# A change to a kernel

A Trainium2 kernel in raw Bass. Each change is traced through the code before it is run; then its result is given, and at the end why.

## The inputs

From the reference program:

~~~python
D_MODEL = 1024
BATCH = 1
SEQ = 512
DEPTH = 1
CHUNK = 64
MIX_WIDTH = D_MODEL
LRU_WIDTH = MIX_WIDTH // 2
ATT_WIDTH = MIX_WIDTH - LRU_WIDTH
LRU_BLOCKS = 8
LRU_BLOCK_W = LRU_WIDTH // LRU_BLOCKS
CONV_W = 4
LRU_C = 8.0
ATT_HEADS = 8
ATT_HEAD_DIM = ATT_WIDTH // ATT_HEADS
Q_BLOCK = 128
D_FF = -(-8 * D_MODEL // (3 * 256)) * 256
IN_COLS = 2 * LRU_WIDTH + 3 * ATT_WIDTH
EPS = 1e-6
CONV_WIDTH = D_MODEL // 2
CONV_GROUPS = 8
CONV_K = 3
ATTN_HEADS = 8
HEAD_DIM = 64
ATTN_WIDTH = ATTN_HEADS * HEAD_DIM
N_BRANCH = 2
FFN_HIDDEN = 2816
FFN_CONV_K = 3
IN_SPLITS = (CONV_WIDTH, CONV_WIDTH, CONV_WIDTH, ATTN_WIDTH, ATTN_WIDTH, ATTN_WIDTH, ATTN_HEADS, N_BRANCH * D_MODEL)
IN_WIDTH = sum(IN_SPLITS)
_drawn_inputs = setup_inputs
def setup_inputs(seed=0):
    out = dict(first_inputs(seed))
    for name, value in second_inputs(seed + 1).items():
        if name != "x":
            out[name + "_2"] = value
    return out
def setup_inputs(seed=0):
    import zlib
    import numpy as np
    out = dict(_drawn_inputs(seed))
    spreads = {}
    factors = {'b_rg': 8.0,
     'b_ig': 8.0,
     'norm_mix_g_2': 2.859,
     'b_gate_2': 8.0,
     'norm_ffn_g_2': 12.461,
     'norm_f_g_2': 7.704}
    for name, (base, spread) in spreads.items():
        noise = np.random.default_rng([zlib.crc32(name.encode()), seed]).standard_normal(out[name].shape)
        drawn = base * np.exp(spread * noise) if base else spread * noise
        out[name] = __import__('jax').numpy.asarray(drawn.astype(out[name].dtype))
    for name, factor in factors.items():
        out[name] = (out[name] * factor).astype(out[name].dtype)
    return out
~~~

## The kernel

This version passes the check below. Parts that the changes do not touch are left out, as marked.

~~~python
from contextlib import ExitStack
import concourse.bass as bass
from concourse import mybir
F32 = mybir.dt.float32
F32R = mybir.dt.float32r
BF16 = mybir.dt.bfloat16
ALU = mybir.AluOpType
ACT = mybir.ActivationFunctionType
P = 128
TOKENS = 512
D = 1024
DC = D // P
TB = TOKENS // P
WIDTH = 512
WC = WIDTH // P
HEADS = 8
HD = WIDTH // HEADS
FF = 2816
FC = FF // P
# ... lines 20 to 22 left out
SLAB = 2048
COLS_A = SLAB // DC
# ... lines 25 to 30 stand in the diff
ROWS = [("norm_mix", 8), ("norm_ffn", 8), ("norm_final", 8), ("conv_w", 16), ("conv_b", 4), ("b_rg", 4),
        ("b_ig", 4), ("lru_lambda", 4), ("norm_lru_out", 4), ("norm_att_out", 4), ("norm_mix_g_2", 8),
# ... lines 33 to 39 left out
NROWS = _n
LRU_HEAD = 0
# ... lines 42 to 49 stand in the diff
    for j in range(n // COLS_A):
        _add(w, "A", 0, DC, c0 + j * COLS_A, COLS_A)
    return first
def _down(w):
    first = len(SLABS)
# ... lines 55 to 60 stand in the diff
S_Q = _cols_a("w_in", 2 * WIDTH, WIDTH)
S_K = _cols_a("w_in", 3 * WIDTH, WIDTH)
S_V = _add("w_in", "B", 0, ROWS_B, 4 * WIDTH, WIDTH)
_add("w_in", "B", ROWS_B, ROWS_B, 4 * WIDTH, WIDTH)
S_OUT_LRU = _add("w_out", "B", 0, WC, 0, WIDTH)
_add("w_out", "B", 0, WC, WIDTH, WIDTH)
S_OUT_ATT = _add("w_out", "B", WC, WC, 0, WIDTH)
_add("w_out", "B", WC, WC, WIDTH, WIDTH)
S_FFN = len(SLABS)
# ... lines 70 to 76 stand in the diff
S_F2 = _add("w_in_2", "A", 0, DC, F_AT, P)
S_V2 = _add("w_in_2", "B", 0, ROWS_B, 5 * WIDTH, WIDTH)
_add("w_in_2", "B", ROWS_B, ROWS_B, 5 * WIDTH, WIDTH)
S_CC = _cols_a("w_in_2", WIDTH, WIDTH)
# ... lines 81 to 89 left out
S_UP = len(SLABS)
# ... lines 91 to 93 left out
S_DOWN2 = _down("w_down_2")
N_SLABS = len(SLABS)
DOWN_SLABS = (N_SLABS - S_DOWN2) // 2
GROUP = []
# ... lines 98 to 104 stand in the diff
    return q + 1 - (WC if q >= C_M2 else 0)
def bank_of(g):
# ... lines 107 to 117 left out
def freed(g):
    s = GROUP.index(g)
    if S_LG <= s < S_Q:
        return "lg_ready", 2 * (s - S_LG + 1)
# ... lines 122 to 128 stand in the diff
        return "gate_pre", DC + 2 * (s - S_GA + 1)
    if S_O2 <= s < S_UP:
        return "src_ready", src_count(C_UP2 + 2 * (s - S_O2) + 1)
    if S_UP <= s < S_DOWN2:
# ... lines 133 to 136 left out
C_MIX, C_LRU, C_ATT, C_FFN, C_MIX2, C_Z2, C_O2, C_M2, C_UP2 = 0, 8, 12, 16, 24, 32, 36, 40, 48
N_MIX, N_LRU, N_ATT, N_FFN, N_FINAL, N_MIX2, N_FFN2 = range(7)
# ... lines 139 to 142 left out
def two_blocks(nc, t, out):
    with ExitStack() as ctx:
        def sb(name, shape, dt=F32, where=None):
            return (where or ctx).enter_context(nc.sbuf_tensor(name, shape, dt))
        def sem(name):
            return ctx.enter_context(nc.semaphore(name))
        xT = sb("xT", [P, DC, TOKENS])
        raw = sb("raw", [P, 2, SLAB])
        w_hi = sb("w_hi", [P, 2, SLAB], F32R)
        w_lo = sb("w_lo", [P, 2, SLAB], F32R)
        tmp = sb("tmp", [P, 6, TOKENS])
# ... lines 154 to 166 left out
        f_bias = sb("f_bias", [HEADS, 1])
        eps = sb("eps", [P, 2])
# ... lines 169 to 179 stand in the diff
        soft_hi = sb("soft_hi", [P, 2, CAUSAL], F32R, inner)
        inner.close()
        lg = sb("lg", [P, WC, TOKENS], F32, scope)
        xc = sb("xc", [P, WC, TOKENS], F32, scope)
# ... lines 184 to 234 left out
        act_scope.close()
        psum = ctx.enter_context(nc.psum_tensor("psum", [P, 8, TOKENS], F32))
        x_in = [sem(f"x_in{b}") for b in range(TB)]
# ... lines 238 to 243 stand in the diff
        row_read = sem("row_read")
        par_done, par_ready = sem("par_done"), sem("par_ready")
# ... lines 246 to 248 left out
        w_hi_ready, w_lo_ready = sem("w_hi_ready"), sem("w_lo_ready")
        slab_done = sem("slab_done")
        evicted = sem("evicted")
        src_ready = sem("src_ready")
        act_hi_ready, act_lo_ready = sem("act_hi_ready"), sem("act_lo_ready")
# ... lines 254 to 265 left out
        soft_hi_ready, soft_lo_ready = sem("soft_hi_ready"), sem("soft_lo_ready")
        suffix_done, att_ready, pv_done = sem("suffix_done"), sem("att_ready"), sem("pv_done")
# ... lines 268 to 273 stand in the diff
        f_parts = sem("f_parts")
# ... lines 275 to 284 left out
        def col(name, j, n=P):
# ... lines 286 to 303 stand in the diff
                sp.dma_start(xin[:, b, :], x_rows[:, b, :]).then_inc(x_in[b], 16)
            load_slab(1)
            r = 0
            for name, n in ROWS[1:]:
                src = t[name]
# ... lines 309 to 311 left out
                sp.dma_start(rows[r:r + n, :], flat.rearrange("(r c) -> r c", c=P)).then_inc(row_in, 16)
                r += n
            taps = t["conv_ffn_w_2"][0].rearrange("k (c p) -> (k c) p", p=P)
            for j in range(2):
                sp.dma_start(tap_rows[:, j, :], taps[j * TAP_ROWS:(j + 1) * TAP_ROWS, :]).then_inc(row_in, 16)
            sp.dma_start(f_bias[:, :], t["b_f_2"].rearrange("a h -> h a")).then_inc(row_in, 16)
            load_slab(2)
            sp.wait_ge(bd_zeroed, 1)
            for g, name in enumerate(("w_rg", "w_ig")):
                for e in range(2):
                    src = t[name][0].rearrange("(c e) i o -> e i c o", e=2)
                    sp.dma_start(gate_bd[64 * e:64 * e + 64, g, :, 64 * e:64 * e + 64], src[e]).then_inc(bd_in, 16)
            for s in range(3, S_FFN):
                load_slab(s)
# ... lines 326 to 332 stand in the diff
                load_slab(S_UP + 1, i)
            for s in range(S_DOWN2, N_SLABS):
                load_slab(s)
                if s == S_DOWN2 + 2:
                    sp.wait_ge(slab_done, S_DOWN2)
                    sp.dma_start(gain_out[:, :], t["norm_f_g_2"].rearrange("(a d) -> a d", a=1).broadcast_to([P, D])).then_inc(gain_in, 16)
            out_rows = out[0].rearrange("(b p) d -> p b d", p=P)
            for b in range(TB):
                sp.wait_ge(xn_scaled, b + 1)
                sp.wait_ge(xn_out, b + 1)
                sp.dma_start(out_rows[:, b, :], xnat[:, b, :]).then_inc(stored, 16)
            sp.wait_ge(stored, 16 * TB)
        @block.gpsimd
        def _(pool):
# ... lines 347 to 367 left out
            g.tensor_copy(ident_bf[:], ident[:]).then_inc(const_bf, 1)
# ... lines 369 to 376 stand in the diff
                        if c == 0:
# ... lines 378 to 390 left out
        def _(act):
            A = nc.scalar.activation
            state = {"sq": 0}
            def split_w(s, i=None, last=False):
                if s >= N_SLABS:
# ... lines 396 to 405 stand in the diff
                    act.wait_ge(sq_summed, n - 1)
                A(sq[:, n % 2], src, ACT.Square, scale=scale).then_inc(sq_ready, 1)
                state["sq"] += 1
            def split_act(q, hi, src, gain, free=None):
                act.wait_ge(src_ready, src_count(q))
                if free is not None:
                    act.wait_ge(slab_done, free)
                A(hi, src, ACT.Copy, scale=gain).then_inc(act_hi_ready, 1)
# ... lines 414 to 419 left out
            A(par[:, 0:FIRST_ROWS], psum[:, 7, 0:FIRST_ROWS], ACT.Copy).then_inc(par_ready, 1)
# ... lines 421 to 428 left out
            A(par[:, FIRST_ROWS:], psum[:, 7, FIRST_ROWS:NROWS + 2 * TAP_ROWS], ACT.Copy).then_inc(par_ready, 1)
# ... lines 430 to 468 left out
            def att_operand(c):
                act.wait_ge(src_ready, C_ATT + c + 1)
# ... lines 471 to 495 left out
            for s in range(S_OUT_LRU, S_FFN):
# ... lines 497 to 499 left out
                if s >= S_OUT_ATT:
                    for c in range(4 * (s - S_OUT_ATT), 4 * (s - S_OUT_ATT) + 4):
                        split_act(C_FFN + c, act_hi[:, c], xT[:, c], col("norm_ffn", c), S_OUT_ATT if c < WC else S_FFN)
# ... lines 503 to 530 stand in the diff
            root(N_FINAL, psum[:, b + 2])
            n_gate = 0
            for s in range(S_K2, S_OA2 - 1):
                split_w(s + 2)
# ... lines 535 to 542 left out
                if S_CC <= s < S_CC + HEADS:
                    h = s - S_CC
                    act.wait_ge(negf_done, h + 1)
                    A(neg_f[:, h], psum[:, bank_of(GROUP[s]) + 3], ACT.Copy).then_inc(negf_ready, 1)
                if S_GC <= s < S_OC2 or S_GA <= s < S_OA2 - 1:
                    for j in range(2):
                        m = n_gate % DC
                        dst = gc[:, m] if n_gate < DC else ga[:, m]
                        act.wait_ge(gate_pre, n_gate + 1)
                        A(dst, tmp[:, n_gate % 4], ACT.Sigmoid, bias=col("b_gate_2", n_gate)).then_inc(gate_ready, 1)
# ... lines 553 to 556 left out
            def exps(h):
                for n, i in enumerate(QUERY_ORDER):
                    act.wait_ge(s_max, TB * h + n + 1)
                    part = probs[:, h % 2, QUERY_AT[i]:QUERY_AT[i] + P * (i + 1)]
                    k = 4 * (h % 2) + i
                    A(part, part, ACT.Exp, bias=small[:, 16 + k:17 + k], scale=-1.0, accum_out=small[:, 32 + k:33 + k]).then_inc(p_exp, 1)
# ... lines 563 to 608 left out
            def square_rows(n):
                b, half = n % TB, n // TB
# ... lines 611 to 621 left out
            for n in range(TB + 2):
# ... lines 623 to 628 left out
                if n >= 2:
# ... lines 630 to 632 left out
                    A(xnat[:, b, 0:WIDTH], xnat[:, b, 0:WIDTH], ACT.Copy, scale=small[:, 52 + b:53 + b]).then_inc(xn_scaled, 1)
        @block.vector
        def _(dve):
            V = nc.vector
            steps = {"n": 0, "evicted": 0}
            def mark(ins):
                steps["n"] += 1
                ins.then_inc(dve_step, 1)
            def settle():
                if steps["n"]:
                    dve.wait_ge(dve_step, steps["n"])
                if steps["evicted"]:
                    dve.wait_ge(evicted, steps["evicted"])
# ... lines 646 to 648 left out
            def split_w(s, i=None):
                if s >= N_SLABS:
                    return
# ... lines 652 to 658 stand in the diff
                if gain is None:
                    ins = V.tensor_tensor(lo, src, hi.bitcast(F32), ALU.subtract)
                else:
                    ins = V.scalar_tensor_tensor(lo, src, gain, hi.bitcast(F32), ALU.mult, ALU.subtract)
                ins.then_inc(act_lo_ready, 1)
            def finished(s, i=None):
                dve.wait_ge(slab_done, s + 1 + (0 if i is None else 2 * i))
            def bank(s, m):
                return psum[:, bank_of(GROUP[s]) + m]
# ... lines 668 to 675 left out
            for c in range(DC):
                dve.wait_ge(x_turned, c + 1)
                V.tensor_copy(xT[:, c], psum[:, c]).then_inc(src_ready, 1)
# ... lines 679 to 686 left out
                mark(V.tensor_tensor(gain_both[:, :], par[:, AT["norm_final"]:AT["norm_final"] + DC],
                                     par[:, AT["norm_mix_g_2"]:AT["norm_mix_g_2"] + DC], ALU.mult))
# ... lines 689 to 797 left out
            for h in range(HEADS):
# ... lines 799 to 801 left out
                if h > EARLY_HEAD and early_part(h - 1) and early_part(h - 1)[1]:
                    m = early_part(h - 1)[0]
                    dve.wait_ge(early_done, m + 1)
                    V.tensor_tensor(xT[:, m], psum[:, 1], xT[:, m], ALU.add).then_inc(early_read, 1)
# ... lines 806 to 826 left out
            for s in (S_OUT_ATT, S_OUT_ATT + 1):
                finished(s)
                for m in range(4):
# ... lines 830 to 833 left out
                    V.tensor_tensor(xT[:, c], xT[:, c], tmp[:, m % 2], ALU.add).then_inc(src_ready, 1)
                    dve.wait_ge(src_ready, src_count(C_FFN + c))
                    if m:
                        split_act(C_FFN + c - 1, act_hi[:, c - 1], act_lo[:, c - 1], xT[:, c - 1], col("norm_ffn", c - 1))
# ... lines 838 to 879 stand in the diff
            V.tensor_tensor(R(N_MIX2), bank(S_K2, 3), R(N_MIX2), ALU.add).then_inc(ms2_ready, 1)
# ... lines 881 to 883 left out
            for s in range(S_K2, S_OA2 - 1):
                finished(s)
                c0 = (s - S_K2) % 2 * 2 if s < S_V2 else (s - S_CC) % 2 * 2
                if s == S_F2:
                    free(V.tensor_tensor(fsum[:, 0], psum[0:HEADS, bank_of(GROUP[s])], rstd[0:HEADS, RSTD_AT[N_MIX2]], ALU.mult))
                    settle()
                    V.tensor_scalar(fsum[:, 0], fsum[:, 0], f_bias[:, 0:1], None, ALU.add).then_inc(f_pre, 1)
# ... lines 891 to 941 left out
                        mark(V.scalar_tensor_tensor(xT[:, c], xT[:, c], col("norm_final", c), R(N_FINAL), ALU.mult, ALU.mult))
# ... lines 943 to 967 left out
            def largest(h):
# ... lines 969 to 971 left out
                at = 16 + 4 * (h % 2)
# ... lines 973 to 979 left out
            def normalise(h):
                at = 32 + 4 * (h % 2)
                for n, i in enumerate(QUERY_ORDER):
# ... lines 983 to 985 left out
                    part = probs[:, h % 2, QUERY_AT[i]:QUERY_AT[i] + P * (i + 1)]
# ... lines 987 to 1017 left out
            for s in range(S_O2, S_UP):
                finished(s)
                for j in range(2):
                    c = 2 * (s - S_O2) + j
                    V.tensor_tensor(xT[:, c], bank(s, j), xT[:, c], ALU.add).then_inc(src_ready, 1)
                split_w(s + 2)
                dve.wait_ge(src_ready, src_count(C_UP2 + c))
# ... lines 1025 to 1027 left out
            with dve.Fori(0, FFN_STEPS) as i:
                for side in range(2):
                    own, to = (0, 2) if side == 0 else (4, 0)
                    finished(S_UP + side, i)
                    for j in range(2):
                        V.tensor_tensor(tmp[:, own + j], bank(S_UP + side, j), R(N_FFN2), ALU.mult).then_inc(up_scaled, 1)
                    if side == 0:
                        split_w(S_UP + 2, i)
                    for j in range(2):
                        dve.wait_ge(up_scaled, 4 * i + (2 * side + j + 1))
                        dve.wait_ge(up_tap, 4 * i + (2 * side + j + 1))
                        V.scalar_tensor_tensor(tmp[:, to + j, 1:], tmp[:, own + j, 0:TOKENS - 1],
                                               tap_col(1, 2 * i + (side * FC + j)), tmp[:, to + j, 1:],
                                               ALU.mult, ALU.add).then_inc(up_mid, 1)
                    for j in range(2):
                        dve.wait_ge(up_mid, 4 * i + (2 * side + j + 1))
                        V.scalar_tensor_tensor(tmp[:, to + j, 2:], tmp[:, own + j, 0:TOKENS - 2],
                                               tap_col(0, 2 * i + (side * FC + j)), tmp[:, to + j, 2:],
                                               ALU.mult, ALU.add).then_inc(up_conv, 1)
                for j in range(2):
                    dve.wait_ge(up_conv, 4 * i + (j + 3))
                    dve.wait_ge(up_silu, 2 * i + (j + 1))
                    V.tensor_tensor(tmp[:, j], tmp[:, j], tmp[:, 2 + j], ALU.mult).then_inc(up_hidden, 1)
# ... lines 1051 to 1062 stand in the diff
                V.tensor_tensor(part, bank(s, b), part, ALU.add).then_inc(xn_sum, 1)
            for s in range(S_DOWN2, N_SLABS - 2):
                finished(s)
                if s == S_DOWN2 + DOWN_SLABS - 1:
# ... lines 1067 to 1081 left out
            for n in range(TB + 2):
# ... lines 1083 to 1085 left out
                if 0 <= n - 1 < TB:
                    b = n - 1
                    dve.wait_ge(xn_sq, TB + b + 1)
                    V.tensor_tensor(small[:, 48 + b:49 + b], small[:, 8 + b:9 + b], small[:, 8 + TB + b:9 + TB + b], ALU.add).then_inc(xn_mean, 1)
                if n >= 2:
# ... lines 1091 to 1095 left out
                    part = xnat[:, b, WIDTH:D]
# ... lines 1097 to 1099 left out
        def _(pe):
            mm = nc.tensor.matmul
            sems = {"evicted": evicted, "lg_ready": lg_ready, "ffn_gate": ffn_gate, "ffn_up": ffn_up,
# ... lines 1103 to 1111 left out
            def wait_w(s, i=None):
                pe.wait_ge(w_lo_ready, s + 1 + (0 if i is None else 2 * i))
            def product(dst, stationary, moving, first, last):
                mm(dst, stationary[0], moving[0], start=first, stop=False)
                mm(dst, stationary[0], moving[1], start=False, stop=False)
                return mm(dst, stationary[1], moving[0], start=False, stop=last)
            def w_part(s, k, c0, n):
                at = k * SLABS[s][5] + c0
# ... lines 1120 to 1133 stand in the diff
                wait_banks(GROUP[s])
                b = bank_of(GROUP[s])
                if q is not None:
                    pe.wait_ge(act_lo_ready, q + WC)
# ... lines 1138 to 1142 left out
                ins.then_inc(slab_done, 1)
            def slab_v(s, part, before=lambda k: None):
# ... lines 1145 to 1153 left out
                ins.then_inc(slab_done, 1)
            def sum_squares(r, bank):
                pe.wait_ge(sq_summed, SQ_DONE[r])
                mm(psum[:, bank], ones[:], acc[:, r % 2], start=True, stop=True).then_inc(ssq_done, 1)
# ... lines 1158 to 1207 left out
            def values(h, weights, v_rows, bank):
                p = HD * (h % 2)
                for kb in range(TB):
                    n = TOKENS - kb * P
                    ins = mm(psum[p:p + HD, bank, kb * P:TOKENS], v_rows[:, kb, h * HD:(h + 1) * HD],
                             weights[:, h % 2, KEY_AT[kb]:KEY_AT[kb] + n], start=kb == 0, stop=kb == TB - 1,
                             skip_group_check=True)
                return ins
            def scores_kq(h):
                for kb in (1, 3, 0, 2):
# ... lines 1218 to 1220 left out
                    dst = columns(h, KEY_AT[kb], n)
                    mm(dst, head_rows(kT, h, kb * P, P), head_rows(qT, h, kb * P, n), start=kb != 3, stop=False,
                       skip_group_check=True)
                    ins = mm(dst[:, 0:P], ident_bf[:], mask_kq[:], start=False, stop=True, skip_group_check=True)
                ins.then_inc(z_done, 1)
            def suffix(h):
                pairs = [(kb, jb) for kb in (0, 1, 3, 2) for jb in range(kb, TB)]
                def part(kb, jb, source, kind):
                    n = TOKENS - jb * P
                    weights = neg_tri if jb == kb else neg_ones
                    return mm(columns(h, KEY_AT[kb] + (jb - kb) * P, n), weights[:].bitcast(F32) if kind == F32 else weights[:],
                              source[:, h % 2, KEY_AT[jb]:KEY_AT[jb] + n], start=False, stop=True, skip_group_check=True)
# ... lines 1233 to 1264 left out
            ins.then_inc(slab_done, 1)
            suffix(0)
            wait_freed(GROUP[S_V])
            for h in range(1, HEADS):
# ... lines 1269 to 1275 left out
                if early_part(h):
                    m, k0 = early_part(h)
# ... lines 1278 to 1281 left out
                    pe.wait_ge(act_lo_ready, C_LRU + (WC if m else k0 + 2))
# ... lines 1283 to 1289 left out
            pe.wait_ge(src_ready, C_ATT + WC)
            sum_squares(N_ATT, 0)
            pe.wait_ge(early_read, EARLY)
# ... lines 1293 to 1299 stand in the diff
                wait_banks(GROUP[s0 + 1])
                slab_a(s0 + 1)
                with pe.Fori(1, FFN_STEPS) as i:
                    for j in range(2):
                        name, _ = freed(GROUP[s0 + j])
# ... lines 1305 to 1310 stand in the diff
                    if part == 0:
                        wait_banks(GROUP[s])
                    b = bank_of(GROUP[s])
# ... lines 1314 to 1325 stand in the diff
                        for m in range(TB):
                            for k in range(SLABS[s][3]):
                                n = SLABS[s][2] + k
                                ins = product(psum[:, b + m], (hid_hi[:, n, m * P:(m + 1) * P], hid_lo[:, n, m * P:(m + 1) * P]),
                                              w_part(s, k, 0, WIDTH), False, n == FC - 1)
                            ins.then_inc(rows_done, 1)
# ... lines 1332 to 1338 stand in the diff
                if S_OC2 <= s < S_GA:
# ... lines 1340 to 1346 stand in the diff
                if s == S_Q2:
# ... lines 1348 to 1353 left out
                if S_CC <= s < S_CC + HEADS:
# ... lines 1355 to 1362 left out
                    mm(psum[:, bank_of(GROUP[s]) + 3], row, f_split[:, 1], start=False, stop=True).then_inc(negf_done, 1)
            def scores_qk(h):
                for i in QUERY_ORDER:
# ... lines 1366 to 1368 left out
                    dst = columns(h, QUERY_AT[i], n)
                    mm(dst, head_rows(q2, h, i * P, P), head_rows(k2, h, 0, n), start=i != 0, stop=False,
                       skip_group_check=True)
# ... lines 1372 to 1419 left out
            pe.wait_ge(act_lo_ready, C_O2 + WC)
# ... lines 1421 to 1423 left out
            ins.then_inc(slab_done, 1)
# ... lines 1425 to 1428 left out
            def turn_x(s):
# ... lines 1430 to 1432 left out
                if k == 0:
                    wait_freed(GROUP[S_DOWN2 - 1])
                else:
                    pe.wait_ge(xn_ready, 1)
                for tb in range(2):
                    for c in range(DC):
                        ins = nc.tensor.transpose(psum[:, 2 * tb + c // 4, (c % 4) * P:(c % 4 + 1) * P],
# ... lines 1440 to 1446 stand in the diff
         "conv_ffn_w_2", "w_down_2", "norm_f_g_2"]
# ... lines 1448 to 1461 left out
~~~

## The check

Each version is built for the chip and then run in the instruction-level simulator with its race detector on. The run must end, and the outputs must be finite and agree with the reference within bounds. A version can fail by a data race, a semaphore race, a deadlock, NaN or inf, wrong values, a read of memory that it has not written, or a refusal by the build. The simulator fills memory that was never written with NaN and refuses most reads of bytes that still belong to an earlier tile.

## Change 1, to the kernel above

~~~diff
--- before.py
+++ after.py
@@ -25,6 +25,8 @@
 ROWS_B = SLAB // WIDTH
 FFN_STEPS = FF // COLS_A
 CAUSAL = sum(TOKENS - P * b for b in range(TB))
+HALF = TOKENS // 2
+KH = FC // 2
 KEY_AT = [512, 128, 1024, 0]
 QUERY_AT = [896, 1024, 512, 0]
 QUERY_ORDER = [3, 2, 0, 1]
@@ -42,8 +44,10 @@
 EARLY, EARLY_HEAD = 2, 3
 TAP_ROWS = 3 * 2 * FC // 2
 SLABS = []
-def _add(w, kind, k0, nk, c0, nc_):
+HOME = []
+def _add(w, kind, k0, nk, c0, nc_, home=None):
     SLABS.append((w, kind, k0, nk, c0, nc_))
+    HOME.append(home or ("raw", sum(h[0] == "raw" for h in HOME), 0))
     return len(SLABS) - 1
 def _cols_a(w, c0, n):
     first = len(SLABS)
@@ -55,6 +59,23 @@
     for half in range(2):
         for k0 in range(0, FC, ROWS_B):
             _add(w, "B", k0, min(ROWS_B, FC - k0), half * WIDTH, WIDTH)
+    return first
+SUBS = [(0, 4), (4, 4), (8, 3)]
+PRODUCTS = [("x", 0, (0, 0), (0, 0)),
+            ("x", 1, (0, 1), (0, 1)),
+            ("raw", 0, (1, 0), (1, 0)),
+            ("x", 2, (1, 1), (0, 0)),
+            ("y", 0, (1, 1), (1, 0)),
+            ("y", 1, (0, 1), (0, 1)),
+            ("x", 3, (1, 0), (1, 1))]
+N_PARTS = len(PRODUCTS) * len(SUBS)
+PRODUCT_BANK = [4, 6, 4, 0, 6, 2, 0]
+MIX2_ORDER = [4, 5, 6, 7, 0, 1, 2, 3]
+def _seven(w):
+    first = len(SLABS)
+    for place, stage, (kh, nh), _ in PRODUCTS:
+        for j, (k0, nk) in enumerate(SUBS):
+            _add(w, "B", kh * KH + k0, nk, nh * WIDTH, WIDTH, (place, j, stage) if place != "raw" else None)
     return first
 S_LX = _cols_a("w_in", 0, WIDTH)
 S_LG = _cols_a("w_in", WIDTH, WIDTH)
@@ -70,7 +91,7 @@
 for _i in range(FFN_STEPS):
     _add("w_ffn_in", "A", 0, DC, _i * COLS_A, COLS_A)
     _add("w_ffn_in", "A", 0, DC, FF + _i * COLS_A, COLS_A)
-S_DOWN = _down("w_ffn_out")
+S_DOWN = _seven("w_ffn_out")
 F_AT = 6 * WIDTH
 S_K2 = _cols_a("w_in_2", 4 * WIDTH, WIDTH)
 S_Q2 = _cols_a("w_in_2", 3 * WIDTH, WIDTH)
@@ -98,7 +119,8 @@
 _g = -1
 for _s in range(N_SLABS):
     _inner = (_s in (S_V + 1, S_V2 + 1)
-              or any(f <= _s < f + 2 * DOWN_SLABS and (_s - f) % DOWN_SLABS for f in (S_DOWN, S_DOWN2)))
+              or S_DOWN <= _s < S_DOWN + N_PARTS and _s not in (S_DOWN, S_DOWN + 9)
+              or S_DOWN2 <= _s < S_DOWN2 + 2 * DOWN_SLABS and (_s - S_DOWN2) % DOWN_SLABS)
     _g += not _inner
     GROUP.append(_g)
 def src_count(q):
@@ -122,7 +144,7 @@
     if S_FFN <= s < S_DOWN:
         return ("ffn_up" if (s - S_FFN) % 2 else "ffn_gate"), 2 * ((s - S_FFN) // 2 + 1)
     if S_DOWN <= s < S_K2:
-        return "src_ready", src_count(C_MIX2 + WC * ((s - S_DOWN) // DOWN_SLABS + 1) - 1)
+        return "src_ready", src_count(C_MIX2 + (WC if s == S_DOWN else 2 * WC) - 1)
     if S_GC <= s < S_OC2:
         return "gate_pre", 2 * (s - S_GC + 1)
     if S_GA <= s < S_OA2:
@@ -169,11 +191,21 @@
         ident_r = sb("ident_r", [HEADS, HEADS], F32R)
         gain_both = sb("gain_both", [P, DC])
         act_scope = ExitStack()
+        act_base = nc.sbuf_base
         act_hi = sb("act_hi", [P, DC, TOKENS], F32R, act_scope)
         act_lo = sb("act_lo", [P, DC, TOKENS], F32R, act_scope)
         scope = ExitStack()
         hid_hi = sb("hid_hi", [P, FC, TOKENS], F32R, scope)
         hid_lo = sb("hid_lo", [P, FC, TOKENS], F32R, scope)
+        scope.close()
+        hid = sb("hid", [P, FC, TOKENS], F32, scope)
+        part_hi = sb("part_hi", [P, 3, 4 * HALF], F32R, scope)
+        part_lo = sb("part_lo", [P, 3, 4 * HALF], F32R, scope)
+        x_buf = [sb("x_buf0", [P, SLAB], F32, scope), sb("x_buf1", [P, SLAB], F32, scope),
+                 nc.alloc_sbuf_tensor_at("x_buf2", [P, 3 * WIDTH], F32, offset=act_base)]
+        y_buf = [nc.alloc_sbuf_tensor_at("y_buf0", [P, SLAB], F32, offset=act_base + 4 * DC * TOKENS),
+                 nc.alloc_sbuf_tensor_at("y_buf1", [P, SLAB], F32, offset=act_base + 4 * DC * TOKENS + 4 * SLAB),
+                 nc.alloc_sbuf_tensor_at("y_buf2", [P, 3 * WIDTH], F32, offset=act_base + 4 * 3 * WIDTH)]
         scope.close()
         lx = sb("lx", [P, WC, TOKENS], F32, scope)
         inner = ExitStack()
@@ -238,6 +270,10 @@
         first_in, row_in = sem("first_in"), sem("row_in")
         bd_in, gain_in = sem("bd_in"), sem("gain_in")
         raw_in = [sem("raw_in0"), sem("raw_in1")]
+        x_chain = [sem(f"x_chain{j}") for j in range(3)]
+        y_chain = [sem(f"y_chain{j}") for j in range(3)]
+        x_added = [sem(f"x_added{j}") for j in range(3)]
+        y_added = [sem(f"y_added{j}") for j in range(3)]
         ident_zeroed, ident_set, const_set = sem("ident_zeroed"), sem("ident_set"), sem("const_set")
         bd_zeroed = sem("bd_zeroed")
         const_bf = sem("const_bf")
@@ -268,6 +304,8 @@
         ffn_gate, ffn_silu = sem("ffn_gate"), sem("ffn_silu")
         ffn_up, ffn_hidden = sem("ffn_up"), sem("ffn_hidden")
         hid_hi_ready, hid_lo_ready = sem("hid_hi_ready"), sem("hid_lo_ready")
+        sum_made, part_hi_ready, part_lo_ready = sem("sum_made"), sem("part_hi_ready"), sem("part_lo_ready")
+        product_kept, rest_begun, quarter_done = sem("product_kept"), sem("rest_begun"), sem("quarter_done")
         xn_sq, xn_mean = sem("xn_sq"), sem("xn_mean")
         f_abs = sem("f_abs")
         ms2_ready, f_pre, f_exp, f_ln, f_sum = sem("ms2_ready"), sem("f_pre"), sem("f_exp"), sem("f_ln"), sem("f_sum")
@@ -286,18 +324,38 @@
             return par[0:n, AT[name] + j:AT[name] + j + 1]
         def tap_col(tap, chunk):
             return par[:, bass.ds(chunk + (NROWS + tap * 2 * FC), 1)]
+        def home(s, n):
+            place, at, _ = HOME[s]
+            if place == "raw":
+                return raw[:, at % 2, 0:n]
+            return (x_buf if place == "x" else y_buf)[at][:, 0:n]
+        def landed(s, step=0):
+            place, at, stage = HOME[s]
+            if place == "raw":
+                return raw_in[at % 2], 16 * (at // 2 + 1 + step)
+            if stage == 0:
+                return (x_chain if place == "x" else y_chain)[at], 16
+            return (x_added if place == "x" else y_added)[at], 16 * stage
+        def quarter(n):
+            kh, th = PRODUCTS[n // 3][3]
+            k0, nk = SUBS[n % 3]
+            return hid[:, kh * KH + k0:kh * KH + k0 + nk, th * HALF:(th + 1) * HALF]
+        def part_view(x, n):
+            nk = SUBS[n % 3][1]
+            return x[:, n % 3, 0:nk * HALF].rearrange("p (k n) -> p k n", k=nk)
         block = ctx.enter_context(nc.Block())
         @block.sync
         def _(sp):
             def load_slab(s, i=None):
                 w, kind, k0, nk, c0, nc_ = SLABS[s]
                 step = 0 if i is None else i
-                if s >= 2 or i is not None:
-                    sp.wait_ge(w_lo_ready, s - 1 + 2 * step)
+                place, at, _ = HOME[s]
+                if place == "raw" and at >= 2:
+                    sp.wait_ge(w_lo_ready, HOME.index(("raw", at - 2, 0)) + 1 + 2 * step)
                 src = t[w][0].rearrange("(k p) n -> p k n", p=P)[:, k0:k0 + nk]
                 src = src[:, :, c0:c0 + nc_] if i is None else src[:, :, bass.ds(i * COLS_A + c0, COLS_A)]
-                dst = raw[:, s % 2, 0:nk * nc_].rearrange("p (k n) -> p k n", k=nk)
-                sp.dma_start(dst, src).then_inc(raw_in[s % 2], 16)
+                dst = home(s, nk * nc_).rearrange("p (k n) -> p k n", k=nk)
+                sp.dma_start(dst, src).then_inc(landed(s)[0], 16)
             load_slab(0)
             x_rows = t["x"][0].rearrange("(b p) d -> p b d", p=P)
             for b in range(TB):
@@ -326,7 +384,14 @@
             with sp.Fori(0, FFN_STEPS) as i:
                 load_slab(S_FFN, i)
                 load_slab(S_FFN + 1, i)
-            for s in range(S_DOWN, S_UP):
+            for s in range(S_DOWN, S_K2):
+                place, at, stage = HOME[s]
+                if stage:
+                    continue
+                if s == S_DOWN + 2:
+                    sp.wait_ge(slab_done, S_DOWN)
+                load_slab(s)
+            for s in range(S_K2, S_UP):
                 load_slab(s)
             with sp.Fori(0, FFN_STEPS) as i:
                 load_slab(S_UP, i)
@@ -369,8 +434,20 @@
             g.tensor_copy(ident_r[:], ident[0:HEADS, 0:HEADS]).then_inc(const_bf, 1)
             g.tensor_copy(neg_tri[:], tmp[:, 1, 0:P]).then_inc(const_bf, 1)
             g.tensor_copy(neg_ones[:], tmp[:, 1, P:2 * P]).then_inc(const_bf, 1)
+            def add_block(s):
+                w, _, k0, nk, c0, nc_ = SLABS[s]
+                place, at, stage = HOME[s]
+                if stage:
+                    used = S_DOWN + 3 * [p[:2] for p in PRODUCTS].index((place, stage - 1)) + at
+                    pool.wait_ge(w_lo_ready, used + 1)
+                    src = t[w][0].rearrange("(k p) n -> p k n", p=P)[:, k0:k0 + nk, c0:c0 + nc_]
+                    g.dma_start(home(s, nk * nc_).rearrange("p (k n) -> p k n", k=nk), src,
+                                accum_op=ALU.add).then_inc(landed(s)[0], 16)
             n = 0
             for rs in ((N_MIX,), (N_LRU,), (N_ATT,), (N_FFN,), (N_FINAL, N_MIX2), (N_FFN2,)):
+                if rs[0] == N_FINAL:
+                    for s in range(S_DOWN, S_K2):
+                        add_block(s)
                 for c in range(4 if rs[0] in (N_LRU, N_ATT) else DC):
                     for r in rs:
                         pool.wait_ge(sq_ready, n + 1)
@@ -396,10 +473,10 @@
                     return
                 step = 0 if i is None else i
                 n = SLABS[s][3] * SLABS[s][5] if i is None else SLAB
-                act.wait_ge(raw_in[s % 2], 16 * (s // 2 + 1 + step))
+                act.wait_ge(*landed(s, step))
                 if s >= 2:
                     act.wait_ge(slab_done, s - 1 + step * 2)
-                A(w_hi[:, s % 2, 0:n], raw[:, s % 2, 0:n], ACT.Copy).then_inc(w_hi_ready, 1)
+                A(w_hi[:, s % 2, 0:n], home(s, n), ACT.Copy).then_inc(w_hi_ready, 1)
             def square(src, scale=1.0):
                 n = state["sq"]
                 if n >= 2:
@@ -503,28 +580,52 @@
                         square(xT[:, c])
             root(N_FFN, psum[:, bank_of(GROUP[S_FFN]) + 3])
             nc.scalar.preload_act_table(ACT.Silu)
-            with act.Fori(0, FFN_STEPS) as i:
-                split_w(S_FFN + 2, i)
+            def silus(i):
                 for j in range(2):
                     act.wait_ge(ffn_gate, 2 * i + (j + 1))
                     A(tmp[:, 2 + j], tmp[:, j], ACT.Silu).then_inc(ffn_silu, 1)
+            def split_part(n):
+                if n >= N_PARTS:
+                    return
+                if n >= 3:
+                    act.wait_ge(slab_done, S_DOWN + n - 2)
+                made = {1: 0, 3: 3, 4: 6, 5: 9}.get(n // 3)
+                if made is not None:
+                    act.wait_ge(sum_made, made + n % 3 + 1)
+                A(part_view(part_hi, n), quarter(n), ACT.Copy).then_inc(part_hi_ready, 1)
+            def keep_product(bank, dst):
+                A(dst.rearrange("p a n -> p (a n)"), psum[:, bank:bank + 2].rearrange("p a n -> p (a n)"),
+                  ACT.Copy).then_inc(product_kept, 1)
+            def mix2_operand(pos):
+                c = MIX2_ORDER[pos]
+                if pos == 0:
+                    act.wait_ge(src_ready, src_count(C_MIX2 + WC - 1))
+                split_act(C_MIX2 + pos, act_hi[:, c], xT[:, c], gain_both[:, c:c + 1])
+                square(xT[:, c])
+                square(xT[:, c], col("norm_final", c))
+            with act.Fori(0, FFN_STEPS - 1) as i:
+                split_w(S_FFN + 2, i)
+                silus(i)
                 split_w(S_FFN + 3, i)
-                for j in range(2):
-                    act.wait_ge(ffn_hidden, 2 * i + (j + 1))
-                    A(hid_hi[:, bass.ds(2 * i + j, 1)].rearrange("p a n -> p (a n)"), tmp[:, 4 + j], ACT.Copy).then_inc(hid_hi_ready, 1)
-            for s in range(S_DOWN, S_K2):
-                split_w(s + 2)
-                half = (s - S_DOWN) // DOWN_SLABS
-                if (s - S_DOWN) % DOWN_SLABS == DOWN_SLABS - 1:
-                    chunks = range(4 * half, 4 * half + 4)
-                    if half == 0:
-                        for c in chunks:
-                            split_act(C_MIX2 + c, act_hi[:, c], xT[:, c], gain_both[:, c:c + 1], S_DOWN)
-                    for c in chunks:
-                        if half:
-                            split_act(C_MIX2 + c, act_hi[:, c], xT[:, c], gain_both[:, c:c + 1], S_DOWN)
-                        square(xT[:, c])
-                        square(xT[:, c], col("norm_final", c))
+                act.wait_ge(ffn_hidden, 2 * i + 2)
+            split_w(S_DOWN)
+            silus(FFN_STEPS - 1)
+            for n in range(3):
+                split_part(n)
+            split_w(S_DOWN + 1)
+            act.wait_ge(ffn_hidden, 2 * FFN_STEPS)
+            for n in range(N_PARTS - 1):
+                split_w(S_DOWN + n + 2)
+                split_part(n + 3)
+                if n in (2, 5):
+                    act.wait_ge(slab_done, S_DOWN + n + 1)
+                    keep_product(PRODUCT_BANK[n // 3], tmp[:, 2 * (n // 3):2 * (n // 3) + 2])
+                if n in (18, 19):
+                    for pos in range(2 * (n - 18), 2 * (n - 18) + 2):
+                        mix2_operand(pos)
+            for pos in range(WC, DC):
+                mix2_operand(pos)
+            split_w(S_K2 + 1)
             b = bank_of(GROUP[S_K2])
             act.wait_ge(ms2_ready, 1)
             A(rstd[:, RSTD_AT[N_MIX2]], rstd[:, RSTD_AT[N_MIX2]], ACT.Sqrt, bias=eps[:, 1:2], scale=1.0 / D).then_inc(root_done, 1)
@@ -652,7 +753,7 @@
                 step = 0 if i is None else i
                 n = SLABS[s][3] * SLABS[s][5] if i is None else SLAB
                 dve.wait_ge(w_hi_ready, s + 1 + 2 * step)
-                V.tensor_tensor(w_lo[:, s % 2, 0:n], raw[:, s % 2, 0:n], w_hi[:, s % 2, 0:n].bitcast(F32),
+                V.tensor_tensor(w_lo[:, s % 2, 0:n], home(s, n), w_hi[:, s % 2, 0:n].bitcast(F32),
                                 ALU.subtract).then_inc(w_lo_ready, 1)
             def split_act(q, hi, lo, src, gain=None):
                 dve.wait_ge(act_hi_ready, q + 1)
@@ -838,42 +939,94 @@
                 split_act(C_FFN + c, act_hi[:, c], act_lo[:, c], xT[:, c], col("norm_ffn", c))
                 split_w(s + 2)
             inverse(N_FFN)
-            with dve.Fori(0, FFN_STEPS) as i:
+            def ffn_step(i, next_gate, next_up):
                 finished(S_FFN, i)
                 for j in range(2):
                     V.tensor_tensor(tmp[:, j], bank(S_FFN, j), R(N_FFN), ALU.mult).then_inc(ffn_gate, 1)
-                split_w(S_FFN + 2, i)
+                next_gate()
                 finished(S_FFN + 1, i)
                 for j in range(2):
                     V.tensor_tensor(tmp[:, 4 + j], bank(S_FFN + 1, j), R(N_FFN), ALU.mult).then_inc(ffn_up, 1)
                 for j in range(2):
                     dve.wait_ge(ffn_up, 2 * i + (j + 1))
                     dve.wait_ge(ffn_silu, 2 * i + (j + 1))
-                    V.tensor_tensor(tmp[:, 4 + j], tmp[:, 4 + j], tmp[:, 2 + j], ALU.mult).then_inc(ffn_hidden, 1)
-                split_w(S_FFN + 3, i)
-                for j in range(2):
-                    dve.wait_ge(ffn_hidden, 2 * i + (j + 1))
-                    dve.wait_ge(hid_hi_ready, 2 * i + (j + 1))
-                    at = bass.ds(2 * i + j, 1)
-                    V.tensor_tensor(hid_lo[:, at].rearrange("p a n -> p (a n)"), tmp[:, 4 + j],
-                                    hid_hi[:, at].rearrange("p a n -> p (a n)").bitcast(F32),
-                                    ALU.subtract).then_inc(hid_lo_ready, 1)
-                dve.wait_ge(hid_lo_ready, 2 * i + 2)
-            for s in range(S_DOWN, S_K2):
-                finished(s)
-                half = (s - S_DOWN) // DOWN_SLABS
-                last = (s - S_DOWN) % DOWN_SLABS == DOWN_SLABS - 1
-                if not last:
-                    split_w(s + 2)
-                    continue
-                for m in range(4):
-                    c = 4 * half + m
-                    V.tensor_tensor(xT[:, c], bank(s, m), xT[:, c], ALU.add).then_inc(src_ready, 1)
-                    dve.wait_ge(src_ready, src_count(C_MIX2 + c))
-                    if m:
-                        split_act(C_MIX2 + c - 1, act_hi[:, c - 1], act_lo[:, c - 1], xT[:, c - 1], gain_both[:, c - 1:c])
-                split_act(C_MIX2 + c, act_hi[:, c], act_lo[:, c], xT[:, c], gain_both[:, c:c + 1])
-                split_w(s + 2)
+                    V.tensor_tensor(hid[:, bass.ds(2 * i + j, 1)].rearrange("p a n -> p (a n)"), tmp[:, 4 + j], tmp[:, 2 + j],
+                                    ALU.mult).then_inc(ffn_hidden, 1)
+                next_up()
+                dve.wait_ge(ffn_hidden, 2 * i + 2)
+            def split_part(n):
+                if n >= N_PARTS:
+                    return
+                dve.wait_ge(part_hi_ready, n + 1)
+                V.tensor_tensor(part_view(part_lo, n), quarter(n), part_view(part_hi, n).bitcast(F32),
+                                ALU.subtract).then_inc(part_lo_ready, 1)
+            with dve.Fori(0, FFN_STEPS - 1) as i:
+                ffn_step(i, lambda: split_w(S_FFN + 2, i), lambda: split_w(S_FFN + 3, i))
+            def last_gate():
+                split_w(S_DOWN)
+                for n in range(3):
+                    split_part(n)
+            ffn_step(FFN_STEPS - 1, last_gate, lambda: split_w(S_DOWN + 1))
+            def block_of(kh, th, j):
+                k0, nk = SUBS[j]
+                return hid[:, kh * KH + k0:kh * KH + k0 + nk, th * HALF:(th + 1) * HALF]
+            def make_sum(n):
+                j = n % 3
+                k0a, k0b, k1a, k1b = block_of(0, 0, j), block_of(0, 1, j), block_of(1, 0, j), block_of(1, 1, j)
+                if n >= 3:
+                    dve.wait_ge(sum_made, n - 2 if n < 9 else n - 5)
+                dst, one, two = ((k0b, k0b, k1b), (k0a, k0a, k0b), (k1a, k1a, k0a), (k0b, k1b, k0a))[n // 3]
+                V.tensor_tensor(dst, one, two, ALU.subtract).then_inc(sum_made, 1)
+            def product(p):
+                b = PRODUCT_BANK[p]
+                return psum[:, b:b + 2].rearrange("p a (m n) -> p (a m) n", n=HALF)
+            def kept(n):
+                return tmp[:, n:n + 2].rearrange("p a (m n) -> p (a m) n", n=HALF)
+            rest, p1, p5 = kept(4), kept(0), kept(2)
+            xq = [[xT[:, nh * WC:(nh + 1) * WC, th * HALF:(th + 1) * HALF] for nh in range(2)] for th in range(2)]
+            for n in range(N_PARTS - 1):
+                if n < 12:
+                    make_sum(n)
+                finished(S_DOWN + n)
+                split_w(S_DOWN + n + 2)
+                split_part(n + 3)
+                if n == 8:
+                    mark(V.tensor_tensor(xq[0][0], product(2), xq[0][0], ALU.add))
+                if n == 11:
+                    dve.wait_ge(product_kept, 2)
+                    V.tensor_tensor(rest, product(3), p1, ALU.subtract).then_inc(rest_begun, 1)
+                    dve.wait_ge(rest_begun, 1)
+                    mark(V.tensor_tensor(xq[1][1], xq[1][1], p5, ALU.add))
+                    settle()
+                    mark(V.tensor_tensor(xq[0][1], xq[0][1], rest, ALU.add))
+                if n == 14:
+                    settle()
+                    mark(V.tensor_tensor(xq[0][1], product(4), xq[0][1], ALU.add))
+                if n == 17:
+                    mark(V.tensor_tensor(rest, product(5), rest, ALU.add))
+                    settle()
+                    mark(V.tensor_tensor(xq[1][0], xq[1][0], rest, ALU.subtract))
+                    settle()
+                    for m in range(WC):
+                        V.tensor_tensor(xT[:, WC + m, HALF:], xT[:, WC + m, HALF:], rest[:, m], ALU.add).then_inc(src_ready, 1)
+                if n in (18, 19):
+                    for pos in range(2 * (n - 18), 2 * (n - 18) + 2):
+                        c = MIX2_ORDER[pos]
+                        dve.wait_ge(src_ready, src_count(C_MIX2 + pos))
+                        split_act(C_MIX2 + pos, act_hi[:, c], act_lo[:, c], xT[:, c], gain_both[:, c:c + 1])
+            for m in range(WC):
+                pos = WC + m
+                if m < 3:
+                    dve.wait_ge(quarter_done, m + 1)
+                else:
+                    finished(S_K2 - 1)
+                V.tensor_tensor(xT[:, m, HALF:], psum[:, PRODUCT_BANK[6] + m // 2, m % 2 * HALF:(m % 2 + 1) * HALF],
+                                xT[:, m, HALF:], ALU.add).then_inc(src_ready, 1)
+                dve.wait_ge(src_ready, src_count(C_MIX2 + pos))
+                if m:
+                    split_act(C_MIX2 + pos - 1, act_hi[:, m - 1], act_lo[:, m - 1], xT[:, m - 1], gain_both[:, m - 1:m])
+            split_act(C_MIX2 + DC - 1, act_hi[:, WC - 1], act_lo[:, WC - 1], xT[:, WC - 1], gain_both[:, WC - 1:WC])
+            split_w(S_K2 + 1)
             dve.wait_ge(ssq_done, N_MIX2 + 1)
             mark(V.tensor_scalar(R(N_MIX2), bank(S_K2, 2), EPS, None, ALU.mult))
             settle()
@@ -1051,12 +1204,12 @@
                 split_w(S_UP + 3, i)
                 for j in range(2):
                     dve.wait_ge(up_hidden, 2 * i + (j + 1))
-                    dve.wait_ge(hid_hi_ready, 2 * i + (FC + j + 1))
+                    dve.wait_ge(hid_hi_ready, 2 * i + (j + 1))
                     at = bass.ds(2 * i + j, 1)
                     V.tensor_tensor(hid_lo[:, at].rearrange("p a n -> p (a n)"), tmp[:, j],
                                     hid_hi[:, at].rearrange("p a n -> p (a n)").bitcast(F32),
                                     ALU.subtract).then_inc(hid_lo_ready, 1)
-                dve.wait_ge(hid_lo_ready, 2 * i + (FC + 2))
+                dve.wait_ge(hid_lo_ready, 2 * i + 2)
             def add_rows(s, n):
                 b, half = n % TB, n // TB
                 part = xnat[:, b, half * WIDTH:(half + 1) * WIDTH]
@@ -1120,14 +1273,14 @@
                 return w_hi[:, s % 2, at:at + n], w_lo[:, s % 2, at:at + n]
             def act_part(chunk, t0=0, n=TOKENS):
                 return act_hi[:, chunk, t0:t0 + n], act_lo[:, chunk, t0:t0 + n]
-            def slab_a(s, q=None, i=None, part=act_part):
+            def slab_a(s, q=None, i=None, part=act_part, order=range(DC)):
                 wait_w(s, i)
                 b = bank_of(GROUP[s])
-                for k in range(DC):
+                for pos, k in enumerate(order):
                     if q is not None:
-                        pe.wait_ge(act_lo_ready, q + k + 1)
+                        pe.wait_ge(act_lo_ready, q + pos + 1)
                     for j in range(SLABS[s][5] // P):
-                        ins = product(psum[:, b + j], w_part(s, k, j * P, P), part(k), k == 0, k == DC - 1)
+                        ins = product(psum[:, b + j], w_part(s, k, j * P, P), part(k), pos == 0, pos == DC - 1)
                 ins.then_inc(slab_done, 1)
             def slab_b(s, part, q=None, order=(0, 1, 2, 3), before_last=None):
                 wait_w(s)
@@ -1293,7 +1446,7 @@
             slab_b(S_OUT_LRU + 1, act_part, order=(1, 2, 3, 0), before_last=lambda: pe.wait_ge(root_done, N_ATT + 1))
             slab_b(S_OUT_ATT, lambda k: act_part(WC + k), q=C_ATT)
             slab_b(S_OUT_ATT + 1, lambda k: act_part(WC + k))
-            def up_and_down(s0, s_down, q, r, transposed, hid0, between):
+            def up(s0, q, r):
                 wait_banks(GROUP[s0])
                 slab_a(s0, q=q)
                 sum_squares(r, bank_of(GROUP[s0]) + 3)
@@ -1305,6 +1458,7 @@
                         per = freed(GROUP[s0 + 2 + j])[1] - freed(GROUP[s0 + j])[1]
                         pe.wait_ge(sems[name], i * per + (freed(GROUP[s0 + j])[1] - per))
                         slab_a(s0 + j, i=i)
+            def down_rows(s_down, between):
                 for s in range(s_down, s_down + 2 * DOWN_SLABS):
                     half, part = (s - s_down) // DOWN_SLABS, (s - s_down) % DOWN_SLABS
                     wait_w(s)
@@ -1314,12 +1468,9 @@
                     for k in range(SLABS[s][3]):
                         n = SLABS[s][2] + k
                         if half == 0:
-                            pe.wait_ge(hid_lo_ready, hid0 + n + 1)
+                            pe.wait_ge(hid_lo_ready, n + 1)
                         for m in range(4):
-                            if transposed:
-                                ins = product(psum[:, b + m], w_part(s, k, m * P, P), (hid_hi[:, n], hid_lo[:, n]),
-                                              n == 0, n == FC - 1)
-                            elif s < N_SLABS - 1:
+                            if s < N_SLABS - 1:
                                 ins = product(psum[:, b + m], (hid_hi[:, n, m * P:(m + 1) * P], hid_lo[:, n, m * P:(m + 1) * P]),
                                               w_part(s, k, 0, WIDTH), n == 0, n == FC - 1)
                     if s == N_SLABS - 1:
@@ -1332,7 +1483,40 @@
                     else:
                         ins.then_inc(slab_done, 1)
                         between(s)
-            up_and_down(S_FFN, S_DOWN, C_FFN, N_FFN, True, 0, lambda s: None)
+            up(S_FFN, C_FFN, N_FFN)
+            def seven_product(n, k, m):
+                at, slot = PRODUCT_BANK[n // 3], n % 3
+                dst = psum[:, at + m // 2, m % 2 * HALF:(m % 2 + 1) * HALF]
+                fresh = n % 3 == 0 and n // 3 not in (2, 4) and k == 0 and m % 2 == 0
+                hi, lo = (x[:, slot, k * HALF:(k + 1) * HALF] for x in (part_hi, part_lo))
+                wh, wl = w_part(S_DOWN + n, k, m * P, P)
+                mm(dst, wh, hi, start=fresh, stop=False, skip_group_check=True)
+                mm(dst, wh, lo, start=False, stop=False, skip_group_check=True)
+                return mm(dst, wl, hi, start=False, stop=True, skip_group_check=True)
+            pe.wait_ge(ffn_gate, 2 * FFN_STEPS)
+            for n in range(N_PARTS):
+                wait_w(S_DOWN + n)
+                pe.wait_ge(part_lo_ready, n + 1)
+                if n == 6:
+                    pe.wait_ge(product_kept, 1)
+                if n == 9:
+                    pe.wait_ge(ffn_up, 2 * FFN_STEPS)
+                if n == 12:
+                    pe.wait_ge(product_kept, 2)
+                if n == 18:
+                    pe.wait_ge(rest_begun, 1)
+                nk = SUBS[n % 3][1]
+                if n < N_PARTS - 1:
+                    for k in range(nk):
+                        for m in range(4):
+                            ins = seven_product(n, k, m)
+                else:
+                    for m in range(4):
+                        for k in range(nk):
+                            ins = seven_product(n, k, m)
+                        if m < 3:
+                            ins.then_inc(quarter_done, 1)
+                ins.then_inc(slab_done, 1)
             for s in list(range(S_K2, S_V2)) + list(range(S_CC, S_OA2 - 1)):
                 if s == S_OC2:
                     pe.wait_ge(negf_ready, HEADS)
@@ -1340,7 +1524,7 @@
                     slab_b(s, lambda k: (z_hi[:, k], z_lo[:, k]), q=C_Z2)
                     continue
                 wait_banks(GROUP[s])
-                slab_a(s, q=C_MIX2 if s == S_K2 else None)
+                slab_a(s, **(dict(q=C_MIX2, order=MIX2_ORDER) if s == S_K2 else {}))
                 if s == S_K2:
                     sum_squares(N_FINAL, bank_of(GROUP[s]) + 2)
                     sum_squares(N_MIX2, bank_of(GROUP[s]) + 3)
@@ -1440,7 +1624,8 @@
                                                   xT[:, c, (2 * k + tb) * P:(2 * k + tb + 1) * P], ident[:])
                 ins.then_inc(xn_turned, 1)
             assert bank_of(GROUP[S_DOWN2]) == 4
-            up_and_down(S_UP, S_DOWN2, C_UP2, N_FFN2, False, FC, turn_x)
+            up(S_UP, C_UP2, N_FFN2)
+            down_rows(S_DOWN2, turn_x)
 NAMES = ["x", "norm_mix", "w_in", "conv_w", "conv_b", "w_rg", "b_rg", "w_ig", "b_ig", "lru_lambda", "norm_lru_out",
          "norm_att_out", "w_out", "norm_ffn", "w_ffn_in", "w_ffn_out", "norm_final", "norm_mix_g_2", "w_in_2", "b_f_2",
          "b_gate_2", "conv_mix_w_2", "w_out_conv_2", "w_out_attn_2", "w_o_2", "norm_ffn_g_2", "w_up_2",
~~~

### Trace

1. The diff, hunk by hunk.
 - Constants: `HALF` = 256, `KH` = 11.
 - Each slab gets a `HOME`; raw slots now count only raw slabs.
 - `_seven` builds 21 slabs (7 products, 3 sub-blocks). `GROUP` starts only at S_DOWN and S_DOWN+9, and `freed` changes to match.
 - SBUF: `hid`, `part_hi`, `part_lo`, `x_buf`, `y_buf`; three of these buffers are laid over act_hi and act_lo.
 - New semaphores: chain, added, sum, part, kept, rest, quarter.
 - SP loads only stage 0; Pool issues accumulating DMAs.
 - ACT and DVE peel the last FFN step, split the parts and combine the products.
 - `hid_hi_ready` and `hid_lo_ready` counts lose the FC offset.
 - PE: `slab_a` takes an order, and `seven_product` replaces the first down projection.

2. Is the algebra right? Write Wkn and hkt.
 - x holds W00, then +W01, +W11, +W10. y holds W11, then +W01.
 - The sums leave k0b = h01-h11, k0a = h00-h01+h11, k1a = h10-k0a, then k0b = h11-k0a = h01-h00.
 - P1+P3 = W00h00 + W10h10. With U = P4-P1, U+P2+P5 = W01h00 + W11h10.
 - U+P6+P2 = W01h01 + W11h11. P7-(U+P6) = W00h01 + W10h11.
 - The code matches: bank 4 adds P3 to P1, bank 6 adds P5 to P2, and `rest` is U, then U+P6. The values hold.

3. Do the start flags fit? A start is issued at sub-block 0, k = 0, m = 0 and 2, once per bank. The Trainium skill's PSUM page says the clear covers the whole bank, so m = 1 and 3 overwrite on first touch. Products 2 and 4 start nothing and add to P1 and P2. Legal.

4. Space. `hid` is 45056 bytes, the two part buffers 24576, and two x buffers 16384: 86016, below the old 90112 for hid_hi plus hid_lo. x_buf2 takes bytes 0-6143 of act_hi and y_buf2 6144-12287; y_buf0 and y_buf1 fill act_lo's 16384. No growth.

5. Can a load overwrite live operands? SP waits `slab_done, S_DOWN` before S_DOWN+2, so x_buf2 and all y loads follow the last FFN matmul. In the other direction, mix2 chunks 4-7 are written after the src_ready increments at n = 17, past the split of S_DOWN+17, the last y slab. Chunks 0-3 follow the n = 18 split of S_DOWN+20, the last x slab.

6. Accumulating DMAs. The skill's DMA page says nothing holds the destination between an accumulate's read and its write. For x stage 1, Pool waits `w_lo_ready` S_DOWN+1..3; that split needed w_hi, which waited for x_chain. Stage 2 waits S_DOWN+4..6, stage 3 S_DOWN+10..12, y stage 1 S_DOWN+13..15. Each x_added step of 16 is behind the preceding read. No two increments overlap, and the queue order gives no cycle.

7. Raw counts. The printed slabs give S_FFN = 14 and S_DOWN = 36. Raw slabs S_DOWN+6..8 get at = 36..38, and S_K2 = 57 gets 39. at = 38 waits w_lo_ready 43, which is slab 42, holder of at = 36. Later slabs differ by 18, an even number. The parity in `landed` and `home` agrees.

8. FFN peel. The loop trips i = 0..9 split slabs 16..35. ACT has ffn_hidden >= 20 when it reads chunks 0..10 for parts 0..2; it waits 22 before the others. The silu buffers are protected by ffn_silu and the end waits. The DVE waits for parts 0..2 come after both gate increments, so ACT is not held.

9. Sums and parts. make_sum(3) overwrites k0a after part_hi_ready 3. make_sum(6) follows the split of part 6 at n = 3. make_sum(9) follows parts 3..5 at n = 0..2. ACT waits sum_made 1..3, 4..6, 7..9 and 10..12 for products 1, 3, 4 and 5. Part n reuses its slot after slab_done S_DOWN+n-2, so slab n-3 is complete.

10. Banks up to n = 17. PE waits ffn_gate 22, kept 1 at n = 6, ffn_up 22 at n = 9, kept 2 at n = 12, and rest_begun at n = 18. `bank_of` is not printed. DVE reads bank 4 after n = 8, bank 0 after n = 11, bank 6 after n = 14 and bank 2 after n = 17, when PE is in other banks or held by these waits.

11. The last slab, n = 20. PE runs m outermost and does `if m < 3: ins.then_inc(quarter_done, 1)`. The destination is bank m//2, columns m%2*256. After m = 0 the count is 1 and PE goes on to m = 1: bank 0, columns 256-511, with no wait. DVE has `dve.wait_ge(quarter_done, m + 1)` and at count 1 reads psum[:, 0, 0:256]. Does anything order that read with the m = 1 writes? DVE's latest waits on other engines are finished(S_DOWN+19), w_hi_ready for S_K2 and act_hi_ready; the ACT split of S_K2 waits for its load and for slab_done S_DOWN+20, which is slab 19 done. None includes m = 1 of slab 20. So a TensorE write and a VectorE read of bank 0, in all quadrants, are unordered.

12. The same occurs at m = 2: count 3 lets DVE read bank 1, columns 0-255, while PE may write columns 256-511. The skill's PSUM page says disjoint columns of one bank and quadrant still collide, and that guarding must be by bank. The older last-slab code gives each m its own bank (`b + m`), so this sharing is new. DVE has about a slab split plus two operand splits first, so the overlap may be missed in time.

13. Remaining places. S_K2 in its order waits q+pos+1, matching act_lo_ready. S_K2 waits for four src_ready increments and the next group for eight; both cover their banks' readers. The hid_lo counts start at zero for the second FFN.

14. Ranking: arithmetic, buffers and semaphore counts close. The one opening is the half-bank handoff by quarter_done, in banks 0 and 1. A detector that goes by ordering and bank reports it on any schedule; one that goes by bytes or by timing may not. The forecast is a data race through a PSUM bank conflict, with real doubt about the detector.

Verdict before the run: it fails with a data race (chance of passing: 45 in 100).

### Result

The version failed with a data race.

~~~text
PsumBankConflict: PSUM bank conflict (core 0): DVE READ(psum) and the earlier PE WRITE(psum) both use PSUM bank 0, partitions 0-31, and nothing orders them: the earlier instruction is PE instruction #2910 and engine DVE is only synchronized with PE instructions through #2901.
Prior Instruction I-5185 :  PE Matmult out=[dt.float32@psum_set+256:[[4096, 128], [1, 256]]] in=[dt.float32r@part_hi_set+2560:[[3072, 128], [1, 256]], dt.float32r@w_lo_set+1152:[[4096, 128], [1, 128]]] start_tensor_calc=False stop_tensor_calc=True tile_size=(128, 128) tile_position=(0, 0)  update:S[quarter_done]++1
Current Instruction I-2118 : DVE TensorTensor wait:S[quarter_done]>=1 out=[dt.float32@xT_set+256:[[4096, 128], [1, 256]]] in=[dt.float32@psum_set:[[4096, 128], [1, 256]], dt.float32@xT_set+256:[[4096, 128], [1, 256]]] op=AluOpType.add  update:S[src_ready]++1
~~~

## Trying a fix

Step 11 found it: PE #2910 is the last matmul of m = 1 (k = 2, columns from 256), nine past #2901, which raised quarter_done to 1. Step 12's bank 1 slip is the same. Handing over whole banks supplies the missing order.

~~~diff
--- before.py
+++ after.py
@@ -1017,6 +1017,6 @@
             for m in range(WC):
                 pos = WC + m
-                if m < 3:
-                    dve.wait_ge(quarter_done, m + 1)
+                if m < 2:
+                    dve.wait_ge(quarter_done, 1)
                 else:
                     finished(S_K2 - 1)
@@ -1515,5 +1515,5 @@
                         for k in range(nk):
                             ins = seven_product(n, k, m)
-                        if m < 3:
+                        if m == 1:
                             ins.then_inc(quarter_done, 1)
                 ins.then_inc(slab_done, 1)
~~~

quarter_done now rises once, after both halves of bank 0; DVE reads bank 1 only after slab_done reaches S_K2. PE then writes neither bank until its next group there, likely behind wait_banks. PE's increment to one needs nothing that DVE does behind either wait, so no deadlock follows, and space is unchanged. What remains is a later fault the stop hid, in the second block or in the final values. Chance of passing: 80 in 100.

The patched version passed the check.

The pass confirms that handing over banks 0 and 1 whole orders DVE's reads; the patched version was not run on a chip. The patch cures the fault, and the wait at `m = 1` only repeats that at `m = 0`. It gives up the overlap within a bank but keeps DVE's work on bank 0 beside PE's on bank 1. The forecast's word on `wait_banks`, whose body is left out, was a guess. Giving each quarter its own bank would be another place to mend, if PE also waited for the earlier read of each bank it takes; that was not tried.

## Why change 1 failed

The deciding rule is on the Trainium skill's PSUM page: two engines must be kept apart by bank and quadrant, since disjoint columns of one bank still collide. In the passing kernel DVE first waited `finished(s)` for the whole last slab, and each `m` had its own bank.

A chip is exposed too: that page gives a collision error and wrong reads, as measured, when such accesses overlap in time. Whether they would overlap here is not run.

The trace in hindsight. Steps 11 and 12 decided it, with the right pair and bank.

Step 1 is false: "three of these buffers are laid over act_hi and act_lo". There are four: `x_buf2`, `y_buf0`, `y_buf1`, `y_buf2`, as step 4 itself lists.

Step 13's "both cover their banks' readers" rests on `wait_banks` and `bank_of`, whose bodies are left out.

The doubt in steps 12 and 14, whether the detector goes by timing or bytes, or by ordering and bank, is settled: it reported disjoint columns of one bank, unordered. The second opening, bank 1 at `m = 2`, is not named by the message; the patched version does not have it, as it waits for the whole slab from `m = 2` on.

To carry over. When a change packs two partial outputs into one PSUM bank and signals the reader after each, check that every matmul write to that bank in the quadrants read is ordered with the read, not only the writes to the columns read: the signal follows the last such write, or the next write waits for the reader.
